# A change to a kernel

A Trainium2 kernel in raw Bass. Each change is traced through the code before it is run; then its result is given, and at the end why.

## The inputs

From the reference program:

~~~python
D_MODEL = 2048
BATCH = 1
SEQ = 256
DEPTH = 1
GRID_W = 64
MIX_WIDTH = D_MODEL
NA_WIDTH = D_MODEL // 4
NA_HEAD_DIM = 64
NA_HEADS = NA_WIDTH // NA_HEAD_DIM
NA_WIN_ROWS = 8
NA_WIN_COLS = 16
RW_WIDTH = 3 * D_MODEL // 8
RW_HEAD_DIM = 64
RW_HEADS = RW_WIDTH // RW_HEAD_DIM
DECAY_LORA = 64
ICLR_LORA = 64
GATE_LORA = 128
RET_WIDTH = MIX_WIDTH - NA_WIDTH - RW_WIDTH
RET_HEAD_DIM = 128
RET_HEADS = RET_WIDTH // RET_HEAD_DIM
RET_CHUNK = 128
NA_IN_COLS = 3 * NA_WIDTH
RW_IN_COLS = 3 * RW_WIDTH + 2 * DECAY_LORA + 2 * ICLR_LORA + GATE_LORA
RET_IN_COLS = 4 * RET_WIDTH
IN_COLS = NA_IN_COLS + RW_IN_COLS + RET_IN_COLS
D_FF = 4 * D_MODEL
NORM_EPS = 1e-6
LNX_EPS = 64e-5
kernel_name = 'hybrid_natten_rwkv7_retention_encoder'
_drawn_inputs = setup_inputs
def setup_inputs(seed: int = 0) -> dict:
    key = jax.random.key(seed)
    ks = jax.random.split(key, 24)
    f32 = jnp.float32
    def nrm(k, shape, scale):
        return jax.random.normal(k, shape, f32) * scale
    def gain(k, shape, base=1.0):
        return base + 0.05 * jax.random.normal(k, shape, f32)
    return {
        'x': nrm(ks[0], (BATCH, SEQ, D_MODEL), 1.0),
        'pre_mix_g': gain(ks[1], (DEPTH, D_MODEL)),
        'w_in': nrm(ks[2], (DEPTH, D_MODEL, IN_COLS), D_MODEL ** -0.5),
        'na_rpb': nrm(ks[3], (DEPTH, NA_HEADS, 2 * NA_WIN_ROWS - 1, 2 * NA_WIN_COLS - 1), 0.5),
        'rw_mu_prev': jax.random.uniform(ks[4], (DEPTH, RW_IN_COLS), f32, 0.0, 0.5),
        'rw_mu_next': jax.random.uniform(ks[5], (DEPTH, RW_IN_COLS), f32, 0.0, 0.5),
        'rw_w0': jax.random.uniform(ks[6], (DEPTH, 2, RW_WIDTH), f32, -4.0, 1.0),
        'rw_w2': nrm(ks[7], (DEPTH, 2, DECAY_LORA, RW_WIDTH), 0.5 * DECAY_LORA ** -0.5),
        'rw_a0': nrm(ks[8], (DEPTH, 2, RW_WIDTH), 0.5),
        'rw_a2': nrm(ks[9], (DEPTH, 2, ICLR_LORA, RW_WIDTH), 0.5 * ICLR_LORA ** -0.5),
        'rw_k_k': gain(ks[10], (DEPTH, RW_WIDTH), 0.85),
        'rw_k_a': gain(ks[11], (DEPTH, RW_WIDTH), 1.0),
        'rw_r_k': nrm(ks[12], (DEPTH, RW_HEADS, RW_HEAD_DIM), 0.1),
        'rw_g2': nrm(ks[13], (DEPTH, GATE_LORA, RW_WIDTH), GATE_LORA ** -0.5),
        'rw_lnx_g': gain(ks[14], (DEPTH, RW_WIDTH)),
        'rw_lnx_b': nrm(ks[15], (DEPTH, RW_WIDTH), 0.02),
        'w_out': nrm(ks[16], (DEPTH, MIX_WIDTH, D_MODEL), MIX_WIDTH ** -0.5),
        'post_mix_g': gain(ks[17], (DEPTH, D_MODEL)),
        'pre_mlp_g': gain(ks[18], (DEPTH, D_MODEL)),
        'w_up': nrm(ks[19], (DEPTH, D_MODEL, D_FF), D_MODEL ** -0.5),
        'w_down': nrm(ks[20], (DEPTH, D_FF, D_MODEL), D_FF ** -0.5),
        'post_mlp_g': gain(ks[21], (DEPTH, D_MODEL)),
    }
def setup_inputs(seed=0):
    import zlib
    import numpy as np
    out = dict(_drawn_inputs(seed))
    spreads = {}
    factors = {'rw_w2': 2.84, 'rw_k_k': 4.04, 'rw_lnx_b': 5.356}
    for name, (base, spread) in spreads.items():
        noise = np.random.default_rng([zlib.crc32(name.encode()), seed]).standard_normal(out[name].shape)
        drawn = base * np.exp(spread * noise) if base else spread * noise
        out[name] = __import__('jax').numpy.asarray(drawn.astype(out[name].dtype))
    for name, factor in factors.items():
        out[name] = (out[name] * factor).astype(out[name].dtype)
    return out
~~~

## The kernel

This version passes the check below. Parts that the changes do not touch are left out, as marked.

~~~python
from contextlib import ExitStack
import math
import numpy as np
import concourse.bass as bass
from concourse import mybir
ALU = mybir.AluOpType
ACT = mybir.ActivationFunctionType
F32 = mybir.dt.float32
F32R = mybir.dt.float32r
AX_X = mybir.AxisListType.X
P = 128
T = 256
# ... lines 13 to 18 left out
NA_T, RW_CT, RET_CT = 3 * NA_W // P, RW_W // P, RET_W // P
# ... lines 20 to 25 left out
C = 64
NC = T // C
LEVELS = [2, 4, 8, 16, 32]
# ... lines 29 to 80 left out
    table, at = {}, 0
# ... lines 82 to 87 left out
def constants():
# ... lines 89 to 94 left out
    half = np.arange(P) // C
# ... lines 96 to 114 left out
    off = np.stack([(j // (2 * m) == t // (2 * m)) & (j // m != t // m) for m in [1] + LEVELS], 1)
# ... lines 116 to 133 left out
def layer(nc, x, pre_mix_g, w_in, na_rpb, rw_mu_prev, rw_mu_next, rw_w0, rw_w2, rw_a0, rw_a2, rw_k_k, rw_k_a,
          rw_r_k, rw_g2, rw_lnx_g, rw_lnx_b, w_out, post_mix_g, pre_mlp_g, w_up, w_down, post_mlp_g,
          cst_d, late_d, decay_d, out):
    with ExitStack() as ctx:
# ... lines 138 to 153 left out
        bank = [psum[:, b] for b in range(8)]
# ... lines 155 to 159 left out
        def vect(name):
            return vec[:, VEC[name][0]:VEC[name][1]]
        ident, ones = const("ident"), const("ones")
        bm_mask = const("bm").rearrange("p (d e t) -> p d e t", d=2, e=2)
        off = const("off").rearrange("p (m t) -> p m t", t=C)
        eye = const("eye")
# ... lines 166 to 175 left out
        zr = cut(0, RW_CT, T)
        zk = cut(1536, RW_CT, T)
# ... lines 178 to 180 left out
        MAIN_T = (X1 - NR_MAIN) // T
        sig_w = cut(X1, 2, T)
        rate = cut(X1 + 512, 2, T)
        kkn = cut(X1 + 1024, T)
# ... lines 185 to 191 left out
        e_inc = cut(X2 + 512, T)
        e_exc = cut(X2 + 768, T)
        e_inv = cut(X2 + 1024, T)
        kd = cut(X2 + 1280, 2, T)
        bn = cut(X2 + 1792, T)
        kk_ss = bn
        tmp = cut(16640, T)
# ... lines 199 to 202 left out
        zd, zt, p1s = (late[:, w] for w in range(3))
# ... lines 204 to 211 left out
        ar, bms, az, bkt, uv, ec = [], [], [], [], [], []
        for q, at in enumerate((Q0, Q1)):
# ... lines 214 to 268 left out
        s = {n: sem(n) for n in (
            "x_in", "x_in_next", "ident_in", "consts_in", "vec_in", "lora_in", "g2_in", "bias_in", "table_in", "decay_in", "gain_in", "x_again", "out_written",
            "eps_set", "ss_done", "sq_done", "rs_done", "xn_ready", "xt_done", "h_hi", "h_lo",
# ... lines 272 to 279 stand in the diff
            "bias_ready", "vna_done", "vna_ready", "q_ready", "sc_done", "mx_ready", "p_ready", "rinv_ready",
            "pt_done", "pt_ready", "o_done", "yq_ready", "yqt_done", "y_na_hi", "y_na_lo",
            "silu_sig", "silu_ready", "rot_in", "rot_done", "qk_ready", "vt_done", "v_tok_ready", "st_done", "st_ready",
# ... lines 283 to 289 stand in the diff
            counter[0] += 1
            ins.then_inc(s[name], 1)
            eng.wait_ge(s[name], counter[0])
        def run(pieces):
            for piece in pieces:
                piece()
        def nothing():
            pass
        def stage_a(gap, feed, tilde, products, level, chunk, starts, closing=(), tail=()):
            def turn(t):
                p = t % 2
                steps = [step for n in range(NC) for step in chunk(t - 1, 1 - p, n)] if t else [nothing] * 3 * NC
                early, between, behind = [()] * 5, [()] * 5, [()] * 5
                if t < RW_CT - 1:
                    square, root, lora_first, lora_second, norm = feed(t + 1)
                    tl = tilde(t + 1, 1 - p)
                    early = [(root,), (), (norm, lora_first), (lora_second,), (tl[0],)]
# ... lines 307 to 349 left out
        def chunks(view):
            return view.rearrange("p (c t) -> p c t", t=C)
        @block.sync
        def _(sp):
            for t in range(TT):
                sp.dma_start(x_in[:, t], x[0, t * P:(t + 1) * P]).then_inc(s[("x_in", "x_in_next")[t]], 16)
            sp.dma_start(ident, cst_d[:, 0:P]).then_inc(s["ident_in"], 16)
# ... lines 357 to 368 left out
            def fetch(h):
                if h >= RAW:
                    sp.wait_ge(s["lo_half"], h - RAW + 1)
# ... lines 372 to 375 left out
                sp.dma_start(dst, src).then_inc(raw_in[h % RAW], 16)
            fetch(0)
            fetch(1)
            sp.dma_start(cst[:, P:CST_N], cst_d[:, P:CST_N]).then_inc(s["consts_in"], 16)
# ... lines 380 to 385 stand in the diff
                for r in range(ROWS):
                    src = bass.AP(tensor=na_rpb.tensor, offset=(r - i + 7) * 31 + WIN - 1 - (GRID_W - 1),
                                  ap=[[1, GRID_W], [15 * 31, NA_HEADS], [1, GRID_W]])
                    dst = bias[half:half + GRID_W, :, i // 2, r * GRID_W:(r + 1) * GRID_W]
                    sp.dma_start(dst, src).then_inc(s["bias_in"], 16)
            sp.dma_start(table, late_d).then_inc(s["table_in"], 16)
            sp.dma_start(decay.rearrange("p h x -> p (h x)"), decay_d).then_inc(s["decay_in"], 16)
            for h in range(BIAS_H, OUT_H + KT):
                fetch(h)
            sp.wait_ge(s["y_na_lo"], NA_T // 3)
            sp.wait_ge(s["y_lo"], RW_CT + RET_CT)
            sp.dma_start(x1, x[0].rearrange("(t p) d -> p t d", p=P)).then_inc(s["x_again"], 16)
            sp.dma_start(gains, post_mix_g.broadcast_to([P, D])).then_inc(s["gain_in"], 16)
            for h in range(OUT_H + KT, UP_H + KT):
                fetch(h)
            sp.wait_ge(s["x1_ready"], 2 * TT)
            sp.dma_start(gains, post_mlp_g.broadcast_to([P, D])).then_inc(s["gain_in"], 16)
            for h in range(UP_H + KT, END_H):
                fetch(h)
            for t in range(TT):
                for j in range(2):
                    cols = slice(j * HALF, (j + 1) * HALF)
                    sp.wait_ge(s["o_ready"], 2 * t + j + 1)
                    sp.dma_start(out[0, t * P:(t + 1) * P, cols], o_sb[:, t, cols]).then_inc(s["out_written"], 16)
            sp.wait_ge(s["out_written"], 16 * 2 * TT)
        @block.gpsimd
        def _(pool):
# ... lines 413 to 415 left out
            pool.dma_start(w2s, rw_w2.rearrange("l d r c -> (l d r) c")).then_inc(s["lora_in"], 16)
            pool.dma_start(a2s, rw_a2.rearrange("l d r c -> (l d r) c")).then_inc(s["lora_in"], 16)
# ... lines 418 to 445 stand in the diff
                run(steps)
                run(between)
                run(behind)
# ... lines 449 to 460 left out
            for h in range(NA_HEADS):
                b_h = bias[:, h].rearrange("p t (r c) -> p (t r) c", c=GRID_W)
                pool.tensor_tensor(b_h, b_h, win, ALU.add).then_inc(s["bias_ready"], 1)
# ... lines 464 to 474 left out
        def _(dve):
# ... lines 476 to 493 left out
            dve.tensor_tensor(small[:, 64:64 + RW_T], small[:, 64:64 + RW_T], vect("mun"), ALU.subtract).then_inc(
                s["coef_ready"], 1)
            dve.tensor_scalar(small[:, 32:32 + RW_CT], vect("ka"), -1.0, 1.0, ALU.mult, ALU.add)
            dve.tensor_scalar(small[:, 48:48 + RW_CT], vect("kk"), -1.0, None, ALU.mult).then_inc(s["coef_ready"], 1)
# ... lines 498 to 535 left out
            def crossed(dst, src, name):
                half = slice(NC, 2 * NC)
                for e in range(2):
                    h, o = slice(e * C, e * C + C), slice((1 - e) * C, (2 - e) * C)
                    last = dve.transpose(dst[o, half].rearrange("p n t -> p (n t)"),
                                         src[h, half].rearrange("p n t -> p (n t)"))
                last.then_inc(s[name], 1)
            def transposed(dst, src, d, name):
                half = slice(d * NC, (d + 1) * NC)
                dve.transpose(dst[:, half].rearrange("p n t -> p (n t)"), src[:, half].rearrange("p n t -> p (n t)")).then_inc(
                    s[name], 1)
            def feed(t):
# ... lines 548 to 553 stand in the diff
                                             ALU.mult).then_inc(s["kk_ready"], 1)
                return [nothing] * 4 + [kk_norm]
            def tilde(t, p):
                r_i = zr[:, t]
                def sums(d):
# ... lines 559 to 562 left out
                    dve.wait_ge(s["exp_ready"], 6 * t + 3 * d)
                    dve.tensor_tensor_scan(cs, keep, s_i, 0.0, ALU.mult, ALU.add).then_inc(s["cum_ready"], 1)
                    dve.wait_ge(s["cum_ready"], 5 * t + (2 * d + 1))
                    if d == 0:
                        dve.tensor_tensor(ce, cs, s_i, ALU.subtract).then_inc(s["cum_ready"], 1)
                    else:
                        dve.tensor_tensor(chunks(ce), chunks(cs)[:, :, C - 1:C].broadcast_to([P, NC, C]), chunks(cs),
# ... lines 570 to 595 stand in the diff
                        dve.tensor_tensor(bms[p][:, (2 * d + e) * NC:(2 * d + e + 1) * NC],
                                          bank[4 + e].rearrange("p (c t) -> p c t", t=P),
# ... lines 598 to 638 stand in the diff
                steps[3]()
                gap()
                run(early[3])
                steps[4]()
                gap()
                run(early[4])
            def level(t, p, n, steps, between, behind):
                def take_p(d):
                    half = slice(d * NC, (d + 1) * NC)
# ... lines 648 to 651 left out
                def take_q(d):
                    half = slice(d * NC, (d + 1) * NC)
                    q_ps = bank[4 + d][:, T:2 * T].rearrange("p (n t) -> p n t", t=C)
                    dve.wait_ge(s["q_done"], 10 * t + (2 * n + d + 1))
                    if n < len(LEVELS) - 1:
                        dve.tensor_tensor(zd[:, half], q_ps, zd[:, half], ALU.add).then_inc(s["zd_ready"], 1)
                        dve.wait_ge(s["zd_ready"], 10 * t + (2 * (n + 1) + d + 1))
# ... lines 659 to 662 left out
                    else:
                        dve.tensor_tensor(az[p][:, half], q_ps, zt[:, half], ALU.add).then_inc(s["z_ready"], 1)
# ... lines 665 to 674 left out
            def chunk(b, q, n):
                gy = [bank[e][:, 0:2 * C].rearrange("p (d v) -> p d v", d=2) for e in range(2)]
                both = slice(n, 2 * NC - n, 2 * NC - 1 - 2 * n)
                def g():
                    dve.wait_ge(s["gy_done"], 4 * b + (n + 1))
                    dve.tensor_copy(gs[C:P], gy[1][C:P]).then_inc(s["g_high"], 1)
                def u():
                    dve.wait_ge(s["u_done"], 4 * b + (n + 1))
                    dve.tensor_copy(uv[q][C:P, both, 1], bank[3][C:P, 0:2 * C].rearrange("p (d v) -> p d v", d=2)).then_inc(
# ... lines 684 to 699 left out
                def add_y():
                    if n < 2:
                        return
                    dve.wait_ge(s["y_done"], 4 * b + (n + 1))
# ... lines 704 to 707 left out
                    dve.tensor_tensor(y_i[C:P, order], gy[0][C:P], y_i[C:P, order], ALU.add).then_inc(s["y_added"], 1)
# ... lines 709 to 712 left out
            def norm_steps(tiles, count):
# ... lines 714 to 718 left out
                def sums():
# ... lines 720 to 724 left out
                def squares():
                    dve.wait_ge(s["bkt_done"], RW_CT)
# ... lines 727 to 729 left out
                def mean_square():
                    dve.tensor_scalar(rstd, rstd, 1.0 / C, LNX_EPS, ALU.mult, ALU.add).then_inc(s["ln_ms"], 1)
                def scale():
                    dve.wait_ge(s["ln_root"], count)
                    nxt(dve.reciprocal(rstd, rstd))
                    dve.tensor_tensor(y, y, rstd.unsqueeze(2).broadcast_to(wide), ALU.mult).then_inc(s["ln_ready"], 1)
# ... lines 736 to 812 left out
            dve.tensor_tensor(o_flat, o_flat, ss.unsqueeze(2).broadcast_to([P, RET_CT * TT, P]), ALU.mult).then_inc(
# ... lines 814 to 838 left out
            def add_half(dst, t, j, rs, name):
                cols = slice(j * HALF, (j + 1) * HALF)
                dve.scalar_tensor_tensor(dst[:, t, cols], y_sb[:, t, cols], rs, x1[:, t, cols], ALU.mult,
                                         ALU.add).then_inc(s[name], 1)
# ... lines 843 to 881 left out
        def _(act):
# ... lines 883 to 897 left out
            def split_h(gain, blocks=range(KT)):
                for k in blocks:
                    act.wait_ge(s["xt_done"], gain[1] + k + 1)
                    act.activation(act_hi[:, k], bank[2 + k % 6][:, 0:T], ACT.Copy,
                                   scale=vect(gain[0])[:, k:k + 1]).then_inc(s["h_hi"], 1)
            def hi(h):
# ... lines 904 to 906 left out
                act.activation(w_hi[:, h % SPLIT], raw[:, h % RAW], ACT.Copy).then_inc(s["hi_half"], 1)
# ... lines 908 to 911 left out
            def to_zs(g):
# ... lines 913 to 916 left out
                act.activation(zpad[:, g % 2, 0:len(tiles), 1:T + 1], ps.rearrange("p (a t) -> p a t", t=T), ACT.Copy)
                for j, n in enumerate(tiles):
                    ct = RW_ORDER[n]
                    last = act.activation(z_of(ct), ps[:, j * T:(j + 1) * T], ACT.Copy, scale=small[:, 64 + ct:65 + ct])
                last.then_inc(s["bank_free"], 1)
            def to_nr(g):
                tiles = group_tiles(g)
                j = tiles[0] - RW_T
                act.wait_ge(s["gemm_half"], 2 * (tiles[-1] + 1))
# ... lines 926 to 937 stand in the diff
            def drain_until(depth):
                while at["drain"] < GROUPS and KT * (group_tiles(at["drain"])[-1] + 1) <= depth:
# ... lines 940 to 953 left out
            def feed(t):
                def square():
                    act.wait_ge(s["pad_free"], 3 + GROUP_OF[K_(t)])
                    act.wait_ge(s["kk_summed"], t)
                    act.activation(kk_sq, zk[:, t], ACT.Square, scale=vect("kk")[:, t:t + 1]).then_inc(s["kk_sqd"], 1)
                def root():
                    act.wait_ge(s["kk_summed"], t + 1)
                    act.wait_ge(s["tilde_ready"], 2 * t)
# ... lines 962 to 965 left out
                def lora(d):
                    act.wait_ge(s["cum_ready"], 5 * t)
                    act.wait_ge(s["kb_ready"], 2 * t)
                    act.wait_ge(s["lora_done"], 2 * t + d + 1)
                    for n, (dst, bias_name) in enumerate(((sig_w, "w0"), (rate, "a0"))):
                        act.activation(dst[:, d], bank[2][:, n * T:(n + 1) * T], ACT.Sigmoid,
                                       bias=vect(bias_name)[:, d * RW_CT + t:d * RW_CT + t + 1]).then_inc(
# ... lines 973 to 980 left out
                return [square, root, lora_first, lora_second, nothing]
            def tilde(t, p):
                def decays(d):
                    if d == 0:
                        act.wait_ge(s["kd_summed"], t)
                        act.wait_ge(s["tilde_ready"], 2 * t)
                        act.wait_ge(s["lora_free"], 4 * t + 4)
                        for e in range(2):
# ... lines 989 to 994 stand in the diff
                    act.activation(e_exc, ce, ACT.Exp, scale=-DECAY).then_inc(s["exp_ready"], 1)
# ... lines 996 to 1001 stand in the diff
                return [lambda: decays(0), nothing, lambda: again(0), lambda: decays(1), nothing, lambda: again(1)]
            def products(t, p, steps, early):
                steps[0]()
                gap()
                run(early[0])
# ... lines 1007 to 1012 stand in the diff
                        s["bkt_ready"], 1)
                steps[2]()
                gap()
                run(early[2])
                steps[3]()
                gap()
                run(early[3])
                steps[4]()
# ... lines 1021 to 1029 left out
            def chunk(b, q, n):
                gy = [bank[e][:, 0:2 * C].rearrange("p (d v) -> p d v", d=2) for e in range(2)]
                both = slice(n, 2 * NC - n, 2 * NC - 1 - 2 * n)
                def g():
                    act.wait_ge(s["gy_done"], 4 * b + (n + 1))
                    act.activation(gs[0:C], gy[0][0:C], ACT.Copy).then_inc(s["g_low"], 1)
                def u():
                    act.wait_ge(s["u_done"], 4 * b + (n + 1))
                    act.activation(uv[q][0:C, both, 0], bank[3][0:C, 0:2 * C].rearrange("p (d v) -> p d v", d=2),
                                   ACT.Copy).then_inc(s["u_low"], 1)
                def y():
                    if n >= 2:
                        return
                    act.wait_ge(s["y_done"], 4 * b + (n + 1))
# ... lines 1044 to 1046 left out
                    act.activation(y_i[C:P, order], gy[0][C:P], ACT.Copy).then_inc(s["y_copied"], 1)
                return g, u, y
            rstd = small[:, 128:128 + RW_CT * NC]
            def root(tiles, count):
                act.wait_ge(s["ln_ms"], count)
                part = rstd[:, tiles.start * NC:tiles.stop * NC]
                act.activation(part, part, ACT.Sqrt).then_inc(s["ln_root"], 1)
            def take_gate(n):
                act.wait_ge(s["gate_done"], n + 1)
                act.activation(gate[:, 2 * n:2 * n + 2].rearrange("p a t -> p (a t)"), gate_bank[n], ACT.Copy).then_inc(
# ... lines 1057 to 1064 left out
            for t in range(TT):
                act.wait_ge(s["vna_done"], t + 1)
                act.wait_ge(s["y_added"], 2 * RW_CT)
                act.activation(v_na[:, t], bank[6 + t], ACT.Copy).then_inc(s["vna_ready"], 1)
            act.wait_ge(s["y_rw_ready"], 1)
            act.activation(silu_s, ret_g, ACT.Sigmoid).then_inc(s["silu_sig"], 1)
            for t in range(RW_CT):
                act.activation(act_hi[:, NA_T // 3 + t], y_rw[:, t], ACT.Copy).then_inc(s["y_rw_hi"], 1)
            act.wait_ge(s["silu_ready"], 1)
            def turn(i):
# ... lines 1075 to 1084 left out
                act.activation(v_tok, bank[7][:, 0:T].rearrange("p (t v) -> p t v", t=TT), ACT.Copy).then_inc(
# ... lines 1086 to 1089 left out
                if attend:
                    act.wait_ge(s["rinv_ready"], i + 1)
                    act.wait_ge(s["o_done"], i + 1)
                    for e in range(2):
                        for t in range(TT):
                            n = 2 * e + t
                            act.activation(yq[:, t, e * C:(e + 1) * C], bank[6][:, (2 * t + e) * C:(2 * t + e + 1) * C],
                                           ACT.Copy, scale=small[:, 168 + n:169 + n]).then_inc(s["yq_ready"], 1)
                act.wait_ge(s["ro_done"], i + 1)
                act.wait_ge(s["ro_ready"], 3 * i)
                act.activation(o_all[:, i].rearrange("p t v -> p (t v)"), bank[7][:, T:2 * T],
                               ACT.Copy).then_inc(s["ro_ready"], 1)
# ... lines 1102 to 1104 left out
                if attend:
                    act.wait_ge(s["yqt_done"], i + 1)
                    act.activation(act_hi[:, i], bank[6][:, T:2 * T], ACT.Copy).then_inc(s["y_na_hi"], 1)
# ... lines 1108 to 1112 left out
            for h in range(RET_CT):
                act.wait_ge(s["yf_ready"], h + 1)
                act.activation(act_hi[:, (NA_W + RW_W) // P + h], y_f[:, h], ACT.Copy).then_inc(s["y_ret_hi"], 1)
# ... lines 1116 to 1155 left out
            def u_split(m):
                act.wait_ge(s["relu_free"], 3 + m // 2)
                act.wait_ge(s["gemm_half"], DOWN_H - 1 if m < U_RING else DOWN_H + 2 * (m - U_RING) + 2)
                act.activation(u_hi[:, m % U_RING], u[:, m], ACT.Copy).then_inc(s["uhi_done"], 1)
# ... lines 1160 to 1169 left out
        def _(pe):
            def turned(src, first):
                def turn_block(k, t):
                    if k in (0, KT // 2):
                        pe.wait_ge(s["xn_ready"], 2 * TT * (first // KT) + 2 * t + 1 + k // (KT // 2))
# ... lines 1175 to 1179 left out
                for k in range(6, KT):
                    pe.wait_ge(s["h_lo"], first + k - 5)
# ... lines 1182 to 1199 left out
            def gap():
                g = at_gap[0]
                for x in range(DONE[g], DONE[g + 1]):
                    n, kt = x // KT, x % KT
                    q = group_of_tile(n)
                    first = group_tiles(q)[0] == n
# ... lines 1206 to 1211 left out
            def feed(t):
# ... lines 1213 to 1223 left out
                    pe.matmul(bank[2][:, 0:T], ones, kk_sq, start=True, stop=True).then_inc(s["kk_summed"], 1)
                def lora_first():
                    if t == 0:
# ... lines 1227 to 1233 stand in the diff
                    lora(1)
                return [nothing, kk_sum, lora_first, lora_second, nothing]
            def tilde(t, p):
                return [nothing] * 6
# ... lines 1238 to 1243 stand in the diff
                            h = slice(e * C, e * C + C)
                            last = pe.matmul(bank[4 + e][:, c * P:(c + 1) * P], bk[h, d, c, e * C:e * C + P],
                                             ar[p][h, d, c, e * C:e * C + P], start=True, stop=True)
                    last.then_inc(s["bm_done"], 1)
# ... lines 1248 to 1254 stand in the diff
                    for c in range(NC):
                        for e in range(2):
                            h, o = slice(e * C, e * C + C), slice((1 - e) * C, (2 - e) * C)
                            last = pe.matmul(bank[2][o, c * C:(c + 1) * C], vst[h, c * C:(c + 1) * C], ident[h, h],
                                             start=True, stop=True)
                    last.then_inc(s["vb_done"], 1)
# ... lines 1261 to 1265 left out
                pe.wait_ge(s["bm_ready"], 4 * t + 2)
# ... lines 1267 to 1271 left out
                pe.wait_ge(s["bm_ready"], 4 * t + 4)
# ... lines 1273 to 1278 left out
                last.then_inc(s["bkt_done"], 1)
# ... lines 1280 to 1288 left out
                pe.wait_ge(s["bkt_ready"], 2 * t + 2)
            def level(t, p, n, steps, between, behind):
                crossing = n < len(LEVELS) - 1
                def tiles():
                    for m in range(NC):
                        for d in range(2):
                            for e in range(2):
                                h, o = slice(e * C, e * C + C), slice((1 - e) * C, (2 - e) * C)
                                yield m, d, e, h, o if d and crossing else h
                def make_p():
                    pe.wait_ge(s["zd_ready"], 10 * t + (2 * n + 2))
                    for m, d, e, h, to in tiles():
                        last = pe.matmul(bank[4 + d][to, m * C:(m + 1) * C], bms[p][h, (2 * d + e) * NC + m, h],
                                         zd[h, d * NC + m], start=True, stop=True)
                        if m == NC - 1 and e == 1:
                            last.then_inc(s["p1_done"], 1)
                def make_q():
                    pe.wait_ge(s["zt_ready"], 10 * t + (2 * n + 2))
                    pe.wait_ge(s["p1_ready"], 10 * t + (2 * n + 2))
                    by, of = (zt, p1s) if crossing else (p1s, zt)
                    for m, d, e, h, at in tiles():
                        last = pe.matmul(bank[4 + d][h, T + m * C:T + (m + 1) * C], by[at, d * NC + m],
                                         of[at, d * NC + m], start=True, stop=True)
# ... lines 1312 to 1314 left out
                run(steps[:1])
                gap()
                run(between)
                make_q()
                run(steps[1:])
                gap()
                run(behind)
            def chunk(b, q, n):
# ... lines 1323 to 1328 stand in the diff
                    else:
# ... lines 1330 to 1343 stand in the diff
                            for e in range(2):
                                h = slice(e * C, e * C + C)
                                last = pe.matmul(gy[e][h, at[d]], ar[q][h, d, cd[d], 2 * e * C:2 * e * C + C], state[h, d],
                                                 start=False, stop=True, skip_group_check=True)
# ... lines 1348 to 1363 left out
                def state_and_y():
                    pe.wait_ge(s["u_low"], 4 * b + (n + 1))
                    pe.wait_ge(s["u_high"], 4 * b + (n + 1))
                    if n < NC - 1:
                        for d in range(2):
                            for e in range(2):
                                last = pe.matmul(bank[3][e * C:(e + 1) * C, d * C:(d + 1) * C],
                                                 bkt[q][:, e, d * NC + cd[d]], uv[q][:, d * NC + cd[d], e],
                                                 start=True, stop=True)
                        last.then_inc(s["s_done"], 1)
                    for d in range(2):
                        for e in range(2):
                            o = slice((1 - e) * C, (2 - e) * C)
                            last = pe.matmul(gy[e][o, at[d]], bms[q][:, (2 * d + e) * NC + cd[d], o],
# ... lines 1378 to 1383 stand in the diff
                for t in range(2 * n, 2 * n + 2):
                    last = pe.matmul(gate_bank[n][:, (t % 2) * T:(t % 2 + 1) * T], g2s[:, t * P:(t + 1) * P], z_gd,
# ... lines 1386 to 1483 left out
            def rows(n, lhs_hi, lhs_lo, first=False, final=False):
                def part(t, j):
                    h = 2 * n + j
                    tokens = slice(t * P, (t + 1) * P)
                    for lhs, w, start, stop in ((lhs_hi, w_hi, first, False), (lhs_hi, w_lo, False, False),
                                                (lhs_lo, w_hi, False, final)):
                        for b in range(2):
                            last = pe.matmul(bank[4 * t + 2 * j + b], lhs[:, tokens],
                                             w[:, h % SPLIT, b * 512:(b + 1) * 512], start=start, stop=stop)
                    return last
                pe.wait_ge(s["lo_half"], 2 * n + 1)
                if final:
                    pe.wait_ge(s["lo_half"], 2 * n + 2)
                    part(0, 0).then_inc(s["quarter_done"], 1)
                    part(0, 1).then_inc(s["quarter_done"], 1)
                    part(1, 0).then_inc(s["quarter_done"], 1)
                    part(1, 1).then_inc(s["gemm_half"], 2)
# ... lines 1501 to 1539 left out
~~~

## The check

Each version is built for the chip and then run in the instruction-level simulator with its race detector on. The run must end, and the outputs must be finite and agree with the reference within bounds. A version can fail by a data race, a semaphore race, a deadlock, NaN or inf, wrong values, a read of memory that it has not written, or a refusal by the build. The simulator fills memory that was never written with NaN and refuses most reads of bytes that still belong to an earlier tile.

## Change 1, to the kernel above

~~~diff
--- before.py
+++ after.py
@@ -272,8 +272,8 @@
             "vec_t", "vec_ready", "coef_ready",
             "hi_half", "lo_half", "gemm_half", "bank_free", "pad_free", "zs_ready",
             "lora_done", "lora_free", "wd_ready", "quarter_done", "kk_sqd", "kk_summed", "kk_root", "kk_ready",
-            "cum_ready", "exp_ready", "kb_ready", "bonus_in", "kd_scaled", "kd_summed", "v_copied", "tilde_ready", "again_ready", "bm_done",
-            "bkt_done", "vb_done", "bm_ready", "bkt_ready", "vb_ready", "zd_ready", "zt_ready", "p0_ready",
+            "cum_ready", "exp_ready", "kb_ready", "bonus_in", "kd_scaled", "kd_ready", "kd_summed", "v_copied", "tilde_ready", "again_ready", "bm_done",
+            "bkt_done", "vb_done", "bm_ready", "bkt_ready", "v_taken", "bonus_out", "query_ready", "zd_ready", "zt_ready", "zt_first", "p0_low", "p0_high",
             "p1_done", "v_part", "p1_ready", "q_done", "z_ready", "gy_done", "g_low", "g_high", "u_done", "u_low", "u_high",
             "s_done", "s_ready", "dec_ready", "y_done", "y_copied", "y_added",
             "ln_ms", "ln_root", "ln_ready", "gate_done", "gate_ready", "yt_done", "y_rw_ready",
@@ -283,7 +283,7 @@
             "ro_done", "ro_ready", "ret_ms", "ret_root", "ret_rs", "on_ready", "ont_done", "yf_ready", "y_ret_hi",
             "y_rw_hi", "y_lo", "yss_done", "ypart_done", "yroot_done", "yrs_done", "x1_ready", "hss_done", "hpart_done", "hroot_done", "hrs_done",
             "relu_free", "uhi_done", "ulo_done", "o_ready",
-            "dve_step", "pool_step")}
+            "dve_step")}
         raw_in = [sem(f"raw_in{r}") for r in range(RAW)]
         block = ctx.enter_context(nc.Block())
         def link(eng, counter, name, ins):
@@ -380,6 +380,7 @@
             for h in range(2, BIAS_H):
                 fetch(h)
             sp.wait_ge(s["tilde_ready"], 2 * RW_CT)
+            sp.wait_ge(s["query_ready"], 2 * RW_CT)
             sp.wait_ge(s["y_done"], NC * (RW_CT - 1))
             for i in range(ROWS):
                 half = GRID_W * (i % 2)
@@ -418,28 +419,58 @@
             def feed(t):
                 return [nothing] * 5
             def tilde(t, p):
-                def direction(d):
-                    pool.wait_ge(s["kd_scaled"], 2 * t + (d + 1))
-                    pool.tensor_tensor(kd[:, d], kd[:, d], zk[:, t], ALU.mult).then_inc(s["pool_step"], 1)
+                def key_rate(d):
                     pool.wait_ge(s["kk_ready"], t + 1)
                     pool.wait_ge(s["tilde_ready"], 2 * t + d)
                     pool.tensor_tensor(bn, kkn, rate[:, d], ALU.mult).then_inc(s["kb_ready"], 1)
                 def first():
                     pool.wait_ge(s["pad_free"], 3 + max(GROUP_OF[K_(t)], GROUP_OF[V_(t)]))
-                    direction(0)
-                def second_and_bonus():
-                    direction(1)
-                    pool.wait_ge(s["pool_step"], 2 * t + 2)
+                    for d in range(2):
+                        pool.wait_ge(s["kd_scaled"], 2 * t + (d + 1))
+                        pool.tensor_tensor(kd[:, d], kd[:, d], zk[:, t], ALU.mult).then_inc(s["kd_ready"], 1)
+                    key_rate(0)
+                def bonus():
+                    pool.wait_ge(s["kd_ready"], 2 * t + 2)
                     pool.wait_ge(s["vb_done"], t)
                     pool.tensor_tensor(tmp, kd[:, 0], kd[:, 1], ALU.add).then_inc(s["kd_summed"], 1)
                     pool.tensor_copy(vst, zv[:, t]).then_inc(s["v_copied"], 1)
-                return [first, nothing, second_and_bonus] + [nothing] * 3
+                def queries(d):
+                    pool.wait_ge(s["kk_ready"], t + 1)
+                    pool.wait_ge(s["exp_ready"], 6 * t + (3 * d + 2))
+                    if t >= 2:
+                        pool.wait_ge(s["y_done"], 4 * (t - 1))
+                    a_ = ar[p][:, d]
+                    pool.tensor_tensor(a_[:, :, 0:C], chunks(kkn), chunks(e_exc), ALU.mult)
+                    pool.tensor_tensor(a_[:, :, C:2 * C], chunks(zr[:, t]), chunks(e_inc), ALU.mult).then_inc(
+                        s["query_ready"], 1)
+                def bonus_and_queries():
+                    bonus()
+                    queries(0)
+                return [first, bonus_and_queries, lambda: key_rate(1), nothing, lambda: queries(1), nothing]
             def products(t, p, steps, early):
                 if t == RW_CT - 1:
                     pool.wait_ge(s["kb_ready"], 2 * RW_CT)
                     pool.wait_ge(s["tilde_ready"], 2 * RW_CT)
                     pool.dma_start(g2s, rw_g2[0]).then_inc(s["g2_in"], 16)
-                for n in range(5):
+                def first_inverse(d):
+                    pool.wait_ge(s["bm_ready"], 4 * t + (2 * d + 2))
+                    half = slice(d * NC, (d + 1) * NC)
+                    if d == 0:
+                        for e in range(2):
+                            h = slice(e * C, e * C + C)
+                            last = pool.tensor_tensor(p1s[h, half], bms[p][h, e * NC:(e + 1) * NC, h],
+                                                      off[h, 0].unsqueeze(1).broadcast_to([C, NC, C]), ALU.mult)
+                        last.then_inc(s["p0_low"], 1)
+                        pool.wait_ge(s["p0_low"], t + 1)
+                    else:
+                        pool.wait_ge(s["p0_high"], t + 1)
+                    pool.tensor_tensor(zt[:, half], p1s[:, half], eye.unsqueeze(1).broadcast_to([P, NC, C]),
+                                       ALU.add).then_inc(s["zt_first"], 1)
+                first_inverse(0)
+                steps[0]()
+                run(early[0])
+                first_inverse(1)
+                for n in range(1, 5):
                     steps[n]()
                     run(early[n])
             def level(t, p, n, steps, between, behind):
@@ -548,6 +579,7 @@
                 def kk_norm():
                     dve.wait_ge(s["kk_root"], t + 1)
                     dve.wait_ge(s["kb_ready"], 2 * t)
+                    dve.wait_ge(s["query_ready"], 2 * t)
                     nxt(dve.tensor_scalar(kk_ss, kk_ss, 1e-12, None, ALU.max))
                     nxt(dve.reciprocal(kk_ss, kk_ss))
                     dve.scalar_tensor_tensor(kkn, zk[:, t], small[:, 48 + t:49 + t], kk_ss, ALU.mult,
@@ -570,26 +602,23 @@
                                           ALU.subtract).then_inc(s["cum_ready"], 1)
                         dve.wait_ge(s["cum_ready"], 5 * t + 4)
                         dve.tensor_tensor(cs, ce, s_i, ALU.add).then_inc(s["cum_ready"], 1)
-                def queries(d):
-                    dve.wait_ge(s["kk_ready"], t + 1)
+                def keys(d):
                     dve.wait_ge(s["exp_ready"], 6 * t + (3 * d + 3))
                     last_t = C - 1 if d == 0 else 0
                     dve.tensor_copy(ec[p][:, d], chunks(e_inc)[:, :, last_t])
-                    a_ = ar[p][:, d]
-                    dve.tensor_tensor(a_[:, :, 0:C], chunks(kkn), chunks(e_exc), ALU.mult)
-                    dve.tensor_tensor(a_[:, :, C:2 * C], chunks(r_i), chunks(e_inc), ALU.mult)
-                def keys(d):
+                    dve.wait_ge(s["kd_ready"], 2 * t + (d + 1))
                     dve.wait_ge(s["kb_ready"], 2 * t + (d + 1))
                     k_ = bk[:, d]
                     dve.scalar_tensor_tensor(k_[:, :, 0:C], chunks(bn), -1.0, chunks(e_inv), ALU.mult, ALU.mult)
                     dve.tensor_tensor(k_[:, :, C:2 * C], chunks(kd[:, d]), chunks(e_inv), ALU.mult).then_inc(
                         s["tilde_ready"], 1)
-                return [lambda d=d, part=part: part(d) for d in range(2) for part in (sums, queries, keys)]
+                return [lambda d=d, part=part: part(d) for d in range(2) for part in (sums, lambda d: None, keys)]
             def products(t, p, steps, early):
                 r_i, v_i = zr[:, t], zv[:, t]
-                dve.wait_ge(s["kd_summed"], t + 1)
-                dve.scalar_tensor_tensor(tmp, tmp, vect("rk")[:, t:t + 1], r_i, ALU.mult, ALU.mult).then_inc(
-                    s["bonus_in"], 1)
+                def bonus():
+                    dve.wait_ge(s["kd_summed"], t + 1)
+                    dve.scalar_tensor_tensor(tmp, tmp, vect("rk")[:, t:t + 1], r_i, ALU.mult, ALU.mult).then_inc(
+                        s["bonus_in"], 1)
                 def mask_products(d):
                     dve.wait_ge(s["bm_done"], 2 * t + (d + 1))
                     for e in range(2):
@@ -598,41 +627,37 @@
                                           bm_mask[:, d, e].unsqueeze(1).broadcast_to([P, NC, P]),
                                           ALU.mult).then_inc(s["bm_ready"], 1)
                 def first_inverse(d):
-                    dve.wait_ge(s["bm_ready"], 4 * t + (2 * d + 2))
-                    for e in range(2):
-                        h = slice(e * C, e * C + C)
-                        to = slice((1 - e) * C, (2 - e) * C) if d else h
-                        last = dve.tensor_tensor(p1s[to, d * NC:(d + 1) * NC],
-                                                 bms[p][h, (2 * d + e) * NC:(2 * d + e + 1) * NC, h],
-                                                 off[h, 0].unsqueeze(1).broadcast_to([C, NC, C]), ALU.mult)
-                    last.then_inc(s["p0_ready"], 1)
-                    dve.wait_ge(s["p0_ready"], 2 * t + (d + 1))
-                    dve.tensor_tensor(zt[:, d * NC:(d + 1) * NC], p1s[:, d * NC:(d + 1) * NC],
-                                      eye.unsqueeze(1).broadcast_to([P, NC, C]), ALU.add).then_inc(s["zt_ready"], 1)
-                    dve.wait_ge(s["zt_ready"], 10 * t + (d + 1))
+                    half = slice(d * NC, (d + 1) * NC)
+                    if d:
+                        dve.wait_ge(s["bm_ready"], 4 * t + 4)
+                        for e in range(2):
+                            h, o = slice(e * C, e * C + C), slice((1 - e) * C, (2 - e) * C)
+                            last = dve.tensor_tensor(p1s[o, half], bms[p][h, (2 + e) * NC:(3 + e) * NC, h],
+                                                     off[h, 0].unsqueeze(1).broadcast_to([C, NC, C]), ALU.mult)
+                        last.then_inc(s["p0_high"], 1)
+                def first_transposed(d):
+                    dve.wait_ge(s["zt_first"], 2 * t + (d + 1))
                     if d:
                         crossed(zd, zt, "zd_ready")
                     else:
                         transposed(zd, zt, d, "zd_ready")
-                def take_v():
+                def take_bonus():
                     dve.wait_ge(s["vb_done"], t + 1)
-                    uv_d = uv[p].rearrange("p (d c) e v -> p d c e v", d=2)
-                    v_ps = bank[2][:, 0:T].rearrange("p (c v) -> p c v", v=C)
-                    for d in range(2):
-                        dve.tensor_copy(uv_d[C:P, d, :, 0, :], v_ps[C:P])
-                        dve.tensor_copy(uv_d[0:C, d, :, 1, :], v_ps[0:C]).then_inc(s["vb_ready"], 1)
-                    dve.tensor_tensor(r_i, bank[2][:, T:2 * T], v_i, ALU.mult).then_inc(s["vb_ready"], 1)
+                    dve.wait_ge(s["v_taken"], t + 1)
+                    dve.tensor_tensor(r_i, bank[2][:, T:2 * T], v_i, ALU.mult).then_inc(s["bonus_out"], 1)
                 mask_products(0)
                 steps[0]()
-                first_inverse(0)
                 gap()
                 run(early[0])
+                bonus()
                 mask_products(1)
+                first_inverse(1)
                 steps[1]()
-                first_inverse(1)
+                first_transposed(0)
                 gap()
                 run(early[1])
-                take_v()
+                take_bonus()
+                first_transposed(1)
                 steps[2]()
                 gap()
                 run(early[2])
@@ -926,12 +951,13 @@
                 if j + 1 >= ZPAD_TILE:
                     act.wait_ge(s["pad_free"], 2 + RW_GROUPS)
                 if MAIN_T <= j < MAIN_T + 4:
-                    act.wait_ge(s["vb_ready"], 3 * (j - MAIN_T + 2))
+                    act.wait_ge(s["bonus_out"], j - MAIN_T + 2)
                     act.wait_ge(s["v_copied"], j - MAIN_T + 2)
                 if j >= MAIN_T + 4:
                     act.wait_ge(s["lora_done"], 2 * RW_CT)
                 if j >= MAIN_T + 6:
                     act.wait_ge(s["tilde_ready"], 2 * RW_CT)
+                    act.wait_ge(s["query_ready"], 2 * RW_CT)
                     act.wait_ge(s["kd_summed"], RW_CT)
                 act.activation(cut(nr_at(j), 2 * T), bank[6 + g % 2], ACT.Copy).then_inc(s["bank_free"], 1)
             at = {"gap": 0, "hi": 1, "drain": 0}
@@ -989,6 +1015,7 @@
                             act.activation(kd[:, e], rate[:, e], ACT.Identity, bias=small[:, 32 + t:33 + t],
                                            scale=vect("ka")[:, t:t + 1]).then_inc(s["kd_scaled"], 1)
                     act.wait_ge(s["cum_ready"], 5 * t + (3 * d + 2))
+                    act.wait_ge(s["query_ready"], 2 * t + d)
                     if d == 1:
                         act.wait_ge(s["tilde_ready"], 2 * t + 1)
                     act.activation(e_inc, cs, ACT.Exp, scale=-DECAY).then_inc(s["exp_ready"], 1)
@@ -996,6 +1023,7 @@
                     act.activation(e_inv, cs, ACT.Exp, scale=DECAY).then_inc(s["exp_ready"], 1)
                 def again(d):
                     act.wait_ge(s["tilde_ready"], 2 * t + (d + 1))
+                    act.wait_ge(s["query_ready"], 2 * t + (d + 1))
                     for v in (ar[p][:, d], bk[:, d]):
                         last = act.activation(v[C:P, :, 2 * C:3 * C], v[C:P, :, 0:C], ACT.Copy)
                     last.then_inc(s["again_ready"], 1)
@@ -1007,6 +1035,13 @@
                 steps[1]()
                 gap()
                 run(early[1])
+                act.wait_ge(s["vb_done"], t + 1)
+                uv_d = uv[p].rearrange("p (d c) e v -> p d c e v", d=2)
+                v_ps = bank[2][:, 0:T].rearrange("p (c v) -> p c v", v=C)
+                for d in range(2):
+                    act.activation(uv_d[C:P, d, :, 0, :], v_ps[C:P], ACT.Copy)
+                    last = act.activation(uv_d[0:C, d, :, 1, :], v_ps[0:C], ACT.Copy)
+                last.then_inc(s["v_taken"], 1)
                 act.wait_ge(s["bkt_done"], t + 1)
                 for e in range(2):
                     act.activation(bkt[p][:, e], bank[4 + e].rearrange("p (n k) -> p n k", k=C), ACT.Copy).then_inc(
@@ -1227,7 +1262,7 @@
                         pe.wait_ge(s["wd_ready"], 1)
                         pe.wait_ge(s["lora_in"], 32)
                     pe.wait_ge(s["kk_root"], t + 1)
-                    pe.wait_ge(s["vb_ready"], 3 * t)
+                    pe.wait_ge(s["bonus_out"], t)
                     lora(0)
                 def lora_second():
                     pe.wait_ge(s["lora_free"], 4 * t + 2)
@@ -1238,6 +1273,7 @@
             def products(t, p, steps, early):
                 def key_products(d):
                     pe.wait_ge(s["tilde_ready"], 2 * t + (d + 1))
+                    pe.wait_ge(s["query_ready"], 2 * t + (d + 1))
                     pe.wait_ge(s["again_ready"], 2 * t + (d + 1))
                     for c in range(NC):
                         for e in range(2):
@@ -1248,7 +1284,6 @@
                 def bonus_and_v():
                     pe.wait_ge(s["v_copied"], t + 1)
                     pe.wait_ge(s["bonus_in"], t + 1)
-                    pe.wait_ge(s["vb_ready"], 3 * t)
                     if t < RW_CT - 1:
                         pe.wait_ge(s["kk_root"], t + 2)
                     pe.matmul(bank[2][:, T:2 * T], ones, tmp, start=True, stop=True)
@@ -1323,6 +1358,16 @@
                 gy = [bank[e][:, 0:2 * C].rearrange("p (d v) -> p d v", d=2) for e in range(2)]
                 cd = (n, NC - 1 - n)
                 at = (0, 1) if n < 2 else (1, 0)
+                def v_part(m):
+                    slot = (0, 1) if m < 2 else (1, 0)
+                    for d in range(2):
+                        c = (m, NC - 1 - m)[d]
+                        for e in range(2):
+                            h, o = slice(e * C, e * C + C), slice((1 - e) * C, (2 - e) * C)
+                            last = pe.matmul(gy[e][h, slot[d]], bms[q][o, (2 * d + e) * NC + c, h],
+                                             uv[q][o, d * NC + c, e], start=d == 0, stop=m == 0,
+                                             skip_group_check=True)
+                    return last
                 def g():
                     if n in (0, 3):
                         pe.wait_ge(s["y_added"], 2 * b + n // 3)
@@ -1330,14 +1375,10 @@
                         pe.wait_ge(s["y_copied"], 2 * b + n)
                     if n == 0:
                         pe.wait_ge(s["z_ready"], 2 * b + 2)
-                    for d in range(2):
-                        for e in range(2):
-                            h, o = slice(e * C, e * C + C), slice((1 - e) * C, (2 - e) * C)
-                            last = pe.matmul(gy[e][h, at[d]], bms[q][o, (2 * d + e) * NC + cd[d], h],
-                                             uv[q][o, d * NC + cd[d], e], start=d == 0, stop=n == 0,
-                                             skip_group_check=True)
+                    if n == 0:
+                        pe.wait_ge(s["v_taken"], b + 1)
+                        last = v_part(0)
                     if n:
-                        last.then_inc(s["v_part"], 1)
                         pe.wait_ge(s["s_ready"], 3 * b + n)
                         pe.wait_ge(s["v_part"], 3 * b + n)
                         for d in range(2):
@@ -1378,6 +1419,8 @@
                                              uv[q][:, d * NC + cd[d], e], start=n == 0 and d == 0, stop=True,
                                              skip_group_check=True)
                     last.then_inc(s["y_done"], 1)
+                    if n < NC - 1:
+                        v_part(n + 1).then_inc(s["v_part"], 1)
                 return g, u, state_and_y
             def gate_products(n):
                 pe.wait_ge(s["g2_in"], 16)
~~~

### Trace

1. The diff, in order.
- Names: `kd_ready`, `v_taken`, `bonus_out`, `query_ready`, `zt_first`, `p0_low`, `p0_high` come in; `vb_ready`, `p0_ready`, `pool_step` go.
- sync: one `query_ready` wait before the bias DMAs.
- gpsimd tilde: both `kd` products first, `bn` split out, `ar` queries taken over from DVE.
- gpsimd products: new `first_inverse`, writing `p1s` and `zt`.
- DVE: `kk_norm` waits on `query_ready`; `queries` removed; `keys` waits on `kd_ready`; bonus later; `first_inverse` reduced to the d=1 `p1s` half; `first_transposed` writes `zd`; the V copy leaves.
- ACT: `query_ready` waits, `bonus_out` in `to_nr`, V copy from bank 2 to `uv`.
- PE: `bonus_out` for `vb_ready`, a `query_ready` wait, `v_part` moved ahead by one chunk in banks 0 and 1.

2. Query operands. Pool waits `kk_ready >= t+1` and `exp_ready >= 6t+3d+2`. ACT increments for `e_inc`, `e_exc`, `e_inv` in that order, so at t=0 the values are 2 (d=0) and 5 (d=1), with both inputs written. ACT rewrites `e_inc` only after `query_ready >= 2t+d`: 0, 1, then 2 at t=1. `kk_norm` for t waits `query_ready >= 2t`, the total that tilde(t-1) leaves. These close.

3. `kd` and `bn`. ACT scales both halves in `decays(0)`, so Pool's two waits, 2t+1 and 2t+2, are met early. `kd_ready` reaches 2t+2 before Pool's bonus, and `keys(d)` waits 2t+d+1. `bn` for d=1 waits `tilde_ready >= 2t+1`, after `keys(0)` read the old value. Closed.

4. Does the later DVE bonus close a cycle with PE? DVE now runs `steps[0]()` first, which waits `gy_done`. PE's `bonus_and_v` waits `bonus_in >= t+1` and, before the last turn, `kk_root >= t+2`. That root needs PE's own `kk_sum` in `early[0]`, so `bonus_and_v` must stand after `early[0]` in the passing code. The exact call lines are left out, but on that order no cycle arises here.

5. V copy and bank 2. ACT waits `vb_done >= t+1`, copies, and increments `v_taken` once. DVE waits `v_taken >= t+1` before reading columns T to 2T, so the two readers of bank 2 are kept apart. `bonus_out` is then t+1, and PE's `lora(0)` for t+1 waits exactly that. The `uv[p]` slot was last read by matmuls of chunk t-2; the Trainium skill's page on TensorE says matmuls complete in program order, so `vb_done` covers them.

6. `v_part` moved ahead. At b=0 the increments come in `state_and_y` of n=0, 1, 2, giving 1, 2, 3; `g` waits 1, 2, 3. It writes `gy[0][0:C]` and `gy[1][C:P]`. The old contents were read before `g_low` and `g_high`, whose data feed `u`, and `state_and_y` follows `u_low` and `u_high`. The printed y reader touches `gy[0][C:P]`, other quadrants of bank 0; the PSUM page of the Trainium skill allows different quadrants at once. The other y lines are left out.

7. Pool's g2s DMA waits `kb_ready` and `tilde_ready` at 2*RW_CT, but not `query_ready`, while Pool's `queries(1)` is still reading `kkn`. Does `g2s` overlay `kkn`? Its placement is left out, so this stays open as a possible race only.

8. The first inverse, d=0. Pool waits `bm_ready >= 4t+2`, writes the low `p1s` half, waits `p0_low >= t+1`, then writes `zt` with `.then_inc(s["zt_first"], 1)`. For d=1 DVE writes the crossed half, increments `p0_high`, and Pool waits t+1. DVE `first_transposed(d)` waits `zt_first >= 2t+d+1` and increments `zd_ready`. The data order holds, and `zd_ready` still reaches 10t+2 before `make_p` of level 0.

9. Who reads `zt` next, and under which name? PE `make_q`, which the diff does not touch, has `pe.wait_ge(s["zt_ready"], 10 * t + (2 * n + 2))`. At t=0, n=0 that is `zt_ready >= 2`. The removed DVE line was `ALU.add).then_inc(s["zt_ready"], 1)`, twice per turn, and these were the first two increments. The new code increments `zt_first` in their place. No added line increments `zt_ready`.

10. Can an unprinted line supply the two? The removed self-wait `dve.wait_ge(s["zt_ready"], 10 * t + (d + 1))` at t=0 named 1 and 2 right after DVE's own increments. An unseen earlier increment would have let that wait pass on the wrong event. The per-turn count of 10 also resolves: 2 initial plus 2 for each of levels 0 to 3, the levels that refresh `zd` and then need a new `zt`. Those come after `take_q`, which begins with `dve.wait_ge(s["q_done"], 10 * t + (2 * n + d + 1))`.

11. The cycle at t=0, n=0: PE `make_p` passes on `zd_ready >= 2`. PE `make_q` waits `zt_ready >= 2` with the count at 0. DVE `take_q(0)` waits `q_done >= 1`, which only `make_q` can bring. DVE stays at `take_q`, so level 0's `zt_ready` increments never run. PE is in order, so no later product, chunk or projection matmul issues. With 5 levels a turn would supply only 8 against the 10 that the waits assume, and even the first 2 are unreachable.

12. Weighing. The possible g2s overlap in step 7 lies in the last turn, RW_CT-1 = 5, and depends on an unseen address. The missing increments strike in turn 0 on every schedule, before any chunk runs. The forecast is that PE and DVE stop at level 0 of the first turn, each waiting on the other, and the run does not end.

Verdict before the run: it deadlocks (chance of passing: 3 in 100).

### Result

The version deadlocked.

~~~text
DeadlockException: Deadlock detected!
simulate(): machine quiescent with 12 timeline(s) still parked — deadlock:
  Core 0: PE waits for DVE, DVE waits for PE.
  Core 0: PE is stuck at I-7498 (EventSemaphore, just before kernel.py:1345): zt_ready (Sem157) is 0 and must be >= 2. DVE I-1555 (StreamTranspose, kernel.py:576) would add 1, but comes 1 instruction after I-1553, where DVE is stuck; 47 more instructions would add to it.
  Core 0: DVE is stuck at I-1553 (TensorTensor, kernel.py:682): q_done (Sem164) is 0 and must be >= 1. PE I-7512 (Matmult, kernel.py:1345) would add 1, but comes 14 instructions after I-7498, where PE is stuck; 59 more instructions would add to it.
  Core 0: SP is stuck at I-155 (DMACopy, kernel.py:376): lo_half (Sem125) is 47 and must be >= 48. DVE I-1563 (TensorTensor, kernel.py:538) would add 1, but comes 6 instructions after I-1553, where DVE is stuck;
~~~

## Trying a fix

Steps 9 to 11 found it: PE at I-7498 needs `zt_ready` 2 and has 0; DVE at I-1553 needs `q_done` 1. SP's `lo_half` follows; the message then cuts off. Pool must supply the two counts, which keeps every `10 * t` wait valid.

~~~diff
--- before.py
+++ after.py
@@ -274,5 +274,5 @@
             "lora_done", "lora_free", "wd_ready", "quarter_done", "kk_sqd", "kk_summed", "kk_root", "kk_ready",
             "cum_ready", "exp_ready", "kb_ready", "bonus_in", "kd_scaled", "kd_ready", "kd_summed", "v_copied", "tilde_ready", "again_ready", "bm_done",
-            "bkt_done", "vb_done", "bm_ready", "bkt_ready", "v_taken", "bonus_out", "query_ready", "zd_ready", "zt_ready", "zt_first", "p0_low", "p0_high",
+            "bkt_done", "vb_done", "bm_ready", "bkt_ready", "v_taken", "bonus_out", "query_ready", "zd_ready", "zt_ready", "p0_low", "p0_high",
             "p1_done", "v_part", "p1_ready", "q_done", "z_ready", "gy_done", "g_low", "g_high", "u_done", "u_low", "u_high",
             "s_done", "s_ready", "dec_ready", "y_done", "y_copied", "y_added",
@@ -466,5 +466,5 @@
                         pool.wait_ge(s["p0_high"], t + 1)
                     pool.tensor_tensor(zt[:, half], p1s[:, half], eye.unsqueeze(1).broadcast_to([P, NC, C]),
-                                       ALU.add).then_inc(s["zt_first"], 1)
+                                       ALU.add).then_inc(s["zt_ready"], 1)
                 first_inverse(0)
                 steps[0]()
@@ -637,5 +637,5 @@
                         last.then_inc(s["p0_high"], 1)
                 def first_transposed(d):
-                    dve.wait_ge(s["zt_first"], 2 * t + (d + 1))
+                    dve.wait_ge(s["zt_ready"], 10 * t + (d + 1))
                     if d:
                         crossed(zd, zt, "zd_ready")
~~~

Pool's 2 and DVE's 8 increments restore 10 per turn. DVE adds only after `q_done`, behind PE's wait; Pool's next pair follows `bm_ready` of the next turn, so two engines on one count should not race. The hidden risk is step 7: the `g2s` DMA does not wait for `query_ready`, and its placement is left out. Later turns and the moved `v_part` are also untested, but passing is more likely than not. Chance of passing: 72 in 100.

The patched version failed with a data race.

~~~text
RaceCondition: Serialization hazard (Pool instruction with Q7 core 4 reading SBUF partitions 64-79 then Pool instruction with Q7 core 0 reading SBUF partitions 64-79): the earlier instruction is Pool instruction #31 and engine Pool is only synchronized with Pool instructions through #29 when the current instruction issues; two Q7 cores both reading, or both writing, the same 16 SBUF partitions at the same time can corrupt data and hang the Pool engine (seen on trn2 hardware). Make the Pool engine wait for the earlier instruction's completion before it issues the current one.
Earlier instruction:
I-952 :  PL TensorTensor out=[dt.float32@arena_set+27584:[[32896, 128], [192, 4], [1, 64]]] in=[dt.float32@arena_set+256:[[32896, 128], [1, 256]], dt.float32@arena_set+15104:[[32896, 128], [1, 256]]] op=AluOpType.mult  update:S[query_ready]++1
Current instruction:
[cut]
~~~

### A second try, on top of the first

The deadlock is gone; it hid a second fault. Pool #31 increments `query_ready`, so it is a second `queries` product, on all 128 partitions: core 4 reads 64-79. The current instruction is cut, but core 0 on 64-79 fits the change's new `first_inverse(0)` at `e` = 1, whose operands start at partition 64. Its wait `bm_ready >= 4t+2` rests on `key_products(0)`, hence only on `query_ready >= 2t+1`. DVE's `keys(1)` also waits for `key_rate(1)`, likely #29; #30 and #31 are then `queries(1)`, unawaited. Pool must wait for `query_ready >= 2t+2`. Placed at the top of `products`, the wait also precedes the `g2s` DMA of step 7 in the last turn. The later `zt` sum already waits for `p0_low`.

~~~diff
--- before.py
+++ after.py
@@ -449,4 +449,5 @@
                 return [first, bonus_and_queries, lambda: key_rate(1), nothing, lambda: queries(1), nothing]
             def products(t, p, steps, early):
+                pool.wait_ge(s["query_ready"], 2 * t + 2)
                 if t == RW_CT - 1:
                     pool.wait_ge(s["kb_ready"], 2 * RW_CT)
~~~

Pool's own earlier `queries(1)` bring the count to 2t+2, so the wait adds no cycle, and the half-partition products start after #31. From t = 2 the `y_done` wait in `queries` likely covers Pool's left-out chunk work as well. Left are unprinted Pool instructions between `queries(1)` and `products`, and faults in later turns that two early stops kept unseen. Chance of passing: 75 in 100.

The patched version passed the check.

The run confirms both repairs together: the counts suffice and the Pool hazard is gone; the patched version was not run on a chip. "Pool must supply" is too strong: PE's wait could instead have followed `zt_first`, with the later counts lowered. The patch gives up the name `zt_first`. The wait at the top of `products` also holds the `e` = 0 product and the `g2s` DMA.

## Why change 1 failed

The deciding rule comes from the code and the message: a wait can pass only if enough increments of that same semaphore can run before it. The change renamed an increment and left its waiter behind. Before it, DVE both wrote `zt` and counted the write on the semaphore that `make_q` awaits. A chip would hang too, because the wait cannot be met on any schedule.

The second fault has its own rule. The Q7 cores of a Pool compute instruction are counted from the operand's start partition, so a half-partition product moves the upper partitions to other cores. Before the change, DVE did both the queries and the half products, so these lines brought no Pool cores together.

The trace in hindsight. The forecast of a deadlock was right. Step 9 decided it, and step 11 followed the cycle as reported.

Step 10 inferred the left-out level increments. The message bears that out: one plus 47 more make 48 over six turns, hence 8 per turn.

Step 8 checked the data order of the first inverse but not which Q7 cores serve its half-partition operands. The second fault, behind the deadlock, is placed there by inference: the message cuts off the current instruction, and the product at `e` = 1 is the one that fits core 0 on partitions 64-79.

Step 4 assumed PE's call order from left-out lines, and step 6 left some y lines unseen. The pass of the patched version shows neither as a fault.

Step 7's `g2s` doubt was not settled. The patched version waits for `query_ready` before that DMA, so its pass does not tell whether the wait was needed there. Whether `g2s` overlays `kkn` is not printed.

To carry over. When an increment is removed or renamed, as when its producer moves to another engine, find every wait on the old semaphore. Recount the increments left per turn against each wait's formula, starting with the first trip. When the new engine is Pool, also check the start partition of each operand against earlier Pool instructions that may still run.
